# A change to a kernel

A Trainium2 kernel in Tile. Each change is traced through the code before it is run; then its result is given, and at the end why.

## The inputs

From the reference program:

~~~python
D_MODEL = 1024
BATCH = 1
SEQ = 1024
DEPTH = 1
CHUNK = 64
D_PLE = 256
N_MIXERS = 4
D_GROUP = D_MODEL // N_MIXERS
D_MIX = N_MIXERS * D_GROUP
HEAD_DIM = 64
N_GROUP_HEADS = D_GROUP // HEAD_DIM
GMLP_BLOCK = 128
DN_CONV = 4
RW_DECAY_LORA = 64
RW_AAA_LORA = 64
RW_GATE_LORA = 128
RW_LNX_EPS = 64e-5
CONF_CONV = 31
D_FF = 256 * round(8 * D_MODEL / (3 * 256))
FFN_CONV = 3
NORM_EPS = 1e-6
LN_EPS = 1e-5
A_COLS = 2 * D_GROUP
B_COLS = 4 * D_GROUP + 2 * N_GROUP_HEADS
C_COLS = 3 * D_GROUP + RW_DECAY_LORA + RW_AAA_LORA + RW_GATE_LORA
D_COLS = 2 * D_GROUP
D_IN = A_COLS + B_COLS + C_COLS + D_COLS
kernel_name = 'hybrid_parallel_group_streaming_encoder'
_first_inputs = setup_inputs
_narrow_inputs = setup_inputs
~~~

The reference program's inputs, by name, type and shape:

~~~text
x: float32 [1, 1024, 1024]
p: float32 [1, 1, 1024, 256]
norm_mix_g: float32 [1, 1024]
w_in: float32 [1, 1024, 3080]
gmlp_v_g: float32 [1, 256]
gmlp_v_b: float32 [1, 256]
gmlp_w_s: float32 [1, 4, 128, 128]
gmlp_b_s: float32 [1, 4, 128]
dn_conv_w: float32 [1, 4, 768]
dn_a_log: float32 [1, 4]
dn_dt_bias: float32 [1, 4]
dn_o_g: float32 [1, 64]
rw_mu: float32 [1, 1024]
rw_w0: float32 [1, 256]
rw_w2: float32 [1, 64, 256]
rw_a0: float32 [1, 256]
rw_a2: float32 [1, 64, 256]
rw_g2: float32 [1, 128, 256]
rw_k_k: float32 [1, 256]
rw_k_a: float32 [1, 256]
rw_r_k: float32 [1, 4, 64]
rw_lnx_g: float32 [1, 256]
rw_lnx_b: float32 [1, 256]
cf_conv_w: float32 [1, 31, 256]
cf_conv_b: float32 [1, 256]
cf_ln_g: float32 [1, 256]
cf_ln_b: float32 [1, 256]
w_out: float32 [1, 1024, 1024]
norm_ffn_g: float32 [1, 1024]
w_ffn_gate: float32 [1, 1024, 2816]
w_ffn_up: float32 [1, 1024, 2816]
ffn_conv_w: float32 [1, 3, 2816]
w_ffn_down: float32 [1, 2816, 1024]
norm_ple_g: float32 [1, 1024]
w_ple_gate: float32 [1, 1024, 1024]
w_ple_proj: float32 [1, 256, 1024]
final_norm_g: float32 [1024]
~~~

## The kernel

This version passes the check below. Parts that the changes do not touch are left out, as marked.

~~~python
from contextlib import ExitStack
import numpy as np
import concourse.bass as bass
import concourse.tile as tile
from concourse import bacc, mybir
from concourse.bass_utils import run_bass_kernel_spmd
from concourse.masks import make_identity
F32 = mybir.dt.float32
F32R = mybir.dt.float32r
BF16 = mybir.dt.bfloat16
AF = mybir.ActivationFunctionType
ALU = mybir.AluOpType
AX = mybir.AxisListType
PSUM = bass.MemoryType.PSUM
P = 128
S = 1024
D = 1024
NT = S // P
KD = D // P
G = 256
H = 4
NFF = 22
RES = float(np.exp(-0.5))
NEG = -1.0e30
PRM = [("dnw", 24), ("dnog", 1), ("mu", 8), ("w0", 2), ("a0", 2),
       ("kk", 2), ("ka", 2), ("rk", 2), ("lnxg", 2), ("lnxb", 2), ("cfw", 62), ("cfb", 2), ("cflg", 2),
       ("cflb", 2), ("ffw", 66), ("alog", 4), ("dtb", 4)]
OFF = {}
# ... lines 29 to 32 left out
NPRM = _o
def layout(i):
    a = {k: np.asarray(v) for k, v in i.items()}
    f = np.ascontiguousarray
    def col(v):
        return v.reshape(-1, P).T
    def tap(w):
        return np.concatenate([col(w[j]) for j in range(w.shape[0])], 1)
    def tiles(w):
        k, n = w.shape
        return f(w.reshape(k // P, P, n // P, P).transpose(2, 1, 0, 3))
    m = lambda n: a[n][0]
    parts = {
        "dnw": tap(m("dn_conv_w")), "dnog": np.tile(m("dn_o_g"), 2)[:, None], "mu": col(m("rw_mu")),
# ... lines 47 to 51 left out
    }
    win = m("w_in")
    b0, c0, d0 = 512, 512 + 1032, 512 + 1032 + 1024
    cols = np.concatenate([win[:, 0:256], win[:, b0:b0 + 1024], win[:, c0:c0 + 1024], win[:, d0:d0 + 512]], 1)
    wv = np.concatenate([win[:, 256:512], win[:, b0 + 1024:b0 + 1032]], 1)
    pos = np.arange(P)
    same = (pos[:, None] // 64) == (pos[None, :] // 64)
# ... lines 59 to 64 left out
    return {
        "x": f(a["x"].reshape(S, D)),
        "p": f(a["p"].reshape(S, 256)),
        "prm": f(np.concatenate([parts[n].reshape(P, c) for n, c in PRM], 1)),
        "win": tiles(cols).reshape(22, P, KD * P),
        "wv": f(wv.reshape(KD, P, 264).transpose(1, 0, 2)),
        "ws": f(m("gmlp_w_s").transpose(2, 0, 1)),
        "bs": f(np.repeat(bs.transpose(1, 0, 2)[:, None], 64, 1).reshape(P, 2, P)),
        "rows": f(np.concatenate([m("gmlp_v_g"), m("gmlp_v_b"), a["final_norm_g"], m("norm_mix_g"), m("norm_ffn_g"),
# ... lines 74 to 84 left out
class Net:
    def __init__(self, tc, ins, out, dbg=None):
        self.tc, self.nc, self.i, self.out, self.dbg = tc, tc.nc, ins, out, dbg or {}
    def dump(self, name, t):
        if name in self.dbg:
            shape = tuple(int(v) for v in t.shape)
            o = self.nc.dram_tensor("dbg_" + name, shape, F32, kind="ExternalOutput").ap()
            self.nc.sync.dma_start(out=o, in_=t)
    def prm(self, name, j=0, n=1):
        return self.prmt[:, OFF[name] + j:OFF[name] + j + n]
    def split(self, raw, tag, shape, bufs, pool, eng=None):
        hi = pool.tile(shape, F32R, name=tag + "h", tag=tag + "h", bufs=bufs)
        lo = pool.tile(shape, F32R, name=tag + "l", tag=tag + "l", bufs=bufs)
        self.nc.scalar.copy(out=hi, in_=raw)
        (eng or self.nc.vector).tensor_sub(out=lo, in0=raw, in1=hi.bitcast(F32))
        return hi, lo
    def top(self):
        return self.tc.high_priority(offset=1000000)
    def load_w(self, src, width=1024, tag="w", bufs=2, pool=None, rawbufs=2):
        pool = pool or self.wp
        with self.top():
            raw = self.wp.tile([P, width], F32, name="raw", tag="raw", bufs=rawbufs)
            self.nc.sync.dma_start(out=raw, in_=src)
            return self.split(raw, tag, [P, width], bufs, pool, self.lo_eng)
    def rsqrt(self, out, ss, scale, eps):
        nc = self.nc
        nc.scalar.activation(out=out, in_=ss, func=AF.Sqrt, scale=scale, bias=self.eps[eps])
        nc.vector.reciprocal(out=out, in_=out)
    def mm3(self, out, lh, ll, rh, rl, start, stop):
        mm = self.nc.tensor.matmul
        mm(out, lh, rh, start=start, stop=False)
        mm(out, lh, rl, start=False, stop=False)
        mm(out, ll, rh, start=False, stop=stop)
    def norm_tile(self, t, xt, g, xn, hT, k=None):
        nc = self.nc
        hh, hl = hT[t // 4]
        ts = slice(t % 4 * P, t % 4 * P + P)
        st = self.small.tile([P, 2], F32, name="nst", tag="nst", bufs=4)
        nc.scalar.activation(out=xn, in_=xt, func=AF.Square, accum_out=st[:, 0:1])
        self.rsqrt(st[:, 1:2], st[:, 0:1], 1.0 / D, 1e-6)
        nc.vector.scalar_tensor_tensor(out=xn, in0=xt, scalar=st[:, 1:2], in1=g, op0=ALU.mult, op1=ALU.mult)
        for k4 in range(2):
            pt = self.mps(k)
            for q in range(4):
                c = k4 * 4 + q
                nc.tensor.transpose(pt[:, q * P:(q + 1) * P], xn[:, c * P:(c + 1) * P], self.ident)
            ks = slice(k4 * 4, k4 * 4 + 4)
            pv = pt.rearrange("p (k s) -> p k s", s=P)
            nc.scalar.copy(out=hh[:, ks, ts], in_=pv)
            nc.vector.tensor_tensor(out=hl[:, ks, ts], in0=pv, in1=hh[:, ks, ts].bitcast(F32), op=ALU.subtract)
    def gain(self, tile, off):
        self.nc.sync.dma_start(out=tile, in_=self.i["rows"][0, off:off + D].partition_broadcast(P))
        return tile
    def proj(self, w, hT, half, k=None):
        wh, wl = w
        hh, hl = hT[half]
        ps = self.mps(k)
        for c in range(KD):
            ks = slice(c * P, (c + 1) * P)
            self.mm3(ps, wh[:, ks], wl[:, ks], hh[:, c], hl[:, c], c == 0, c == KD - 1)
        return ps
    def taps(self, y, ps, half, ws, tails):
        nc = self.nc
        V = nc.vector
        n = len(ws) - 1
        yh = y[:, half * 512:half * 512 + 512]
        nc.scalar.activation(out=yh, in_=ps, func=AF.Identity, scale=ws[0])
        if half == 0:
            tails.append(self.small.tile([P, 3], F32, name="tail", tag="tail", bufs=4))
            V.tensor_copy(out=tails[0][:, 0:n], in_=ps[:, 512 - n:512])
        for j in range(1, n + 1):
            V.scalar_tensor_tensor(out=yh[:, j:], in0=ps[:, 0:512 - j], scalar=ws[j], in1=yh[:, j:], op0=ALU.mult, op1=ALU.add)
            if half == 1:
                V.scalar_tensor_tensor(out=yh[:, 0:j], in0=tails[0][:, n - j:n], scalar=ws[j], in1=yh[:, 0:j],
                                       op0=ALU.mult, op1=ALU.add)
    def invert(self, pool, A, Lsign):
        nc = self.nc
        X, tmp = pool("X"), pool("Xt")
        nc.vector.memset(X, 0.0)
        nc.vector.memset(X.rearrange("p a b -> p (a b)")[:, 0::33], 1.0)
        tf = tmp.rearrange("p a b -> p (a b)")
        op = ALU.subtract if Lsign > 0 else ALU.add
        for j in range(31):
            n, m = 31 - j, j + 1
            t3 = tf[:, 0:n * m].rearrange("p (a b) -> p a b", b=m)
            cuts = [0, n // 2, n] if n >= 4 else [0, n]
            parts = [slice(a, b) for a, b in zip(cuts, cuts[1:])]
            for q in parts:
                k = q.stop - q.start
                nc.vector.tensor_tensor(out=t3[:, q], in0=A[:, j + 1 + q.start:j + 1 + q.stop, j:j + 1].broadcast_to([P, k, m]),
                                        in1=X[:, j:j + 1, 0:m].broadcast_to([P, k, m]), op=ALU.mult)
            for q in parts:
                rows = slice(j + 1 + q.start, j + 1 + q.stop)
                nc.vector.tensor_tensor(out=X[:, rows, 0:m], in0=X[:, rows, 0:m], in1=t3[:, q], op=op)
        return X
    def body(self):
        tc, nc, I = self.tc, self.nc, self.i
        ex = ExitStack()
        cp = ex.enter_context(tc.tile_pool(name="cp", bufs=1))
        self.lo_eng = nc.gpsimd
        self.ident = cp.tile([P, P], F32, name="ident")
        make_identity(nc, self.ident)
        self.prmt = cp.tile([P, NPRM], F32, name="prmt")
        cst = cp.tile([P, 448], F32, name="cst")
        nc.scalar.dma_start(out=self.prmt, in_=I["prm"])
        nc.scalar.dma_start(out=cst, in_=I["cst"][:, 0:448])
        self.incl, self.same = cst[:, 0:P], cst[:, P:2 * P]
        self.m3 = cst[:, 2 * P:].rearrange("p (k i) -> p k i", k=3)
        self.id64 = cp.tile([P, 64], F32, name="id64")
        nc.vector.tensor_copy(out=self.id64[0:64], in_=self.ident[0:64, 0:64])
        nc.vector.tensor_copy(out=self.id64[64:128], in_=self.ident[64:128, 64:128])
        self.eps = {}
        for v in (1e-6, 1e-5, 64e-5):
            e = cp.tile([P, 1], F32, name=f"eps{len(self.eps)}")
            nc.vector.memset(e, v)
            self.eps[v] = e
        dr = ex.enter_context(tc.tile_pool(name="dr", bufs=1, space=bass.MemoryType.DRAM))
        dt = lambda n, k: dr.tile([P, 2 * k, S], F32, name=n)
        self.d_oa, self.d_ob, self.d_od = dt("d_oa", 1), dt("d_ob", 1), dt("d_od", 1)
        self.d_sg, self.d_c = dt("d_sg", 1), dt("d_c", 7)
        self.d_v = dr.tile([P, NT, G], F32, name="d_v")
        self.d_qe = dr.tile([P, NT, G], F32, name="d_qe")
        self.d_at = dr.tile([P, NT, G], F32, name="d_at")
        self.rot = 0
        self.psm = ex.enter_context(tc.tile_pool(name="psm", bufs=1, space=PSUM))
        self.small = ex.enter_context(tc.tile_pool(name="small", bufs=1))
        self.sdec = self.small.tile([P, 2, 16], F32, name="sdec")
        with ExitStack() as e2:
            with tc.tile_pool(name="hp", bufs=1, side="right") as hp:
                hh, hl = hp.tile([P, KD, S], F32R, name="hTh"), hp.tile([P, KD, S], F32R, name="hTl")
                self.hT = [(hh[:, :, j * 512:j * 512 + 512], hl[:, :, j * 512:j * 512 + 512]) for j in range(2)]
                self.phase1(e2)
        right = lambda n: ex.enter_context(tc.tile_pool(name=n, bufs=1, side="right"))
        self.h = right("op").tile([P, NT, D], F32, name="h")
        self.wp = right("wp2")
        self.wo = right("wo")
        self.wout_early()
        self.fh = right("fh")
        self.hT = [(self.fh.tile([P, KD, 512], F32R, name="fhT0h"), self.fh.tile([P, KD, 512], F32R, name="fhT0l"))]
        with ExitStack() as e2:
            self.phase2(e2)
        with ExitStack() as e2:
            self.ffn(e2)
        ex.close()
    def mps(self, k=None):
        self.rot += 1
        k = k or "abch"[self.rot % 4]
        return self.psm.tile([P, 512], F32, name="mps", tag="ps" + k, bufs=2)
    def phase1(self, ex):
        tc, nc, I = self.tc, self.nc, self.i
        self.wp = ex.enter_context(tc.tile_pool(name="wp", bufs=1))
        mixp = ex.enter_context(tc.tile_pool(name="mixp", bufs=1))
        with ExitStack() as e:
            bq = e.enter_context(tc.tile_pool(name="bq", bufs=1))
            self.negb, self.identb = bq.tile([P, 64], BF16, name="negb"), bq.tile([P, P], BF16, name="identb")
            nc.vector.tensor_copy(out=self.identb, in_=self.ident)
            with tc.tile_pool(name="qp", bufs=1) as qp:
                with tc.tile_pool(name="ar", bufs=1) as ar:
                    self.ar = ar
                    self.at = lambda name, shape=None, dt=F32: ar.tile(shape or [P, S], dt, name=name, tag="a", bufs=7)
                    self.dt = lambda name, shape=None, dt=F32: ar.tile(shape or [P, S], dt, name=name, tag="d", bufs=6)
                    g = self.gain(self.dt("ng"), 1536)
                    def norm(t):
                        xt = self.at("xt")
                        nc.sync.dma_start(out=xt, in_=I["x"][t * P:(t + 1) * P, :])
                        self.norm_tile(t, xt, g, self.at("nxn"), self.hT, "bc"[t % 2])
                    gls = self.conformer_in(norm)
                    negf = self.dt("negf", [P, 64])
                    nc.sync.dma_start(out=negf, in_=I["cst"][:, 448:512])
                    nc.gpsimd.tensor_copy(out=self.negb, in_=negf)
                    base = tc.cur_priority
                    tc.cur_priority = base + 5000
                    ys = self.conformer_conv(gls)
                    tc.cur_priority = base
                    self.vproj(bq)
                    self.gmlp()
                    self.deltanet_prep(bq, qp, lambda: self.conformer_out(ys))
                    B = self.deltanet_pass1(bq)
                    self.deltanet_gates()
            with tc.tile_pool(name="p2", bufs=1) as self.p2:
                B["S"] = self.p2.tile([P, 2, 64], F32, name="bS", tag="bS", bufs=4)
                nc.vector.memset(B["S"], 0.0)
                bd = self.make_bd(self.p2, "b", ("T", "M", "A", "K", "E", "S"), 2)
                self.deltanet_tiles(B, bd)
        mix = self.rwkv_in(mixp)
        ar2 = ex.enter_context(tc.tile_pool(name="ar2", bufs=1))
        self.ar = ar2
        self.at2 = lambda name: ar2.tile([P, S], F32, name=name, tag="a2", bufs=13)
        self.rwkv_prep(mix)
    def wout_early(self):
        tc, nc, I = self.tc, self.nc, self.i
        for t in range(NT):
            nc.sync.dma_start(out=self.h[:, t, :], in_=I["x"][t * P:(t + 1) * P, :])
        self.base = tc.cur_priority
        tc.cur_priority = self.base + 100000
        for ms in ((3, 0), (1,)):
            w = [self.wout_load(m) for m in ms]
            for t in range(NT):
                ofs = []
                for m in ms:
                    of = self.wo.tile([P, 2, P], F32, name="oaf", tag="oaf", bufs=2)
                    nc.sync.dma_start(out=of, in_=(self.d_oa, self.d_ob, None, self.d_od)[m][:, :, t * P:(t + 1) * P])
                    ofs.append(of)
                for _ in self.wout_tile(t, ofs, w):
                    pass
        tc.cur_priority = self.base
    def phase2(self, ex):
        tc, nc, I = self.tc, self.nc, self.i
        base = self.base
        ip = ex.enter_context(tc.tile_pool(name="ip", bufs=1))
        with tc.tile_pool(name="p1c", bufs=1) as self.p1:
            C = self.rwkv_pass1(ip)
        self.p2 = ex.enter_context(tc.tile_pool(name="p2c", bufs=1))
        C["S"] = self.p2.tile([P, 2, 64], F32, name="rS", tag="rS", bufs=4)
        nc.vector.memset(C["S"], 0.0)
        tc.cur_priority = base + 110000
        w = self.wout_load(2)
        self.fg = self.gain(self.fh.tile([P, D], F32, name="ng", tag="ng", bufs=1), 2560)
        tc.cur_priority = base + 2000
        bd = self.make_bd(self.p2, "s", ("T", "M", "A3", "K", "K2", "E", "S"), 2)
        def after(t, oc):
            yield from self.wout_tile(t, [oc], [w])
            if t < 4:
                self.fnorm(t)
        self.rwkv_tiles(C, bd, after)
        tc.cur_priority = base + 200000
    def fnorm(self, t):
        self.norm_tile(t, self.h[:, t, :], self.fg, self.wo.tile([P, D], F32, name="nxn", tag="nxn", bufs=1), self.hT, "h")
    def wout_load(self, m):
        return [self.load_w(self.i["wout"][2 * m + k], bufs=4) for k in range(2)]
    def wout_tile(self, t, ofs, ws):
        nc = self.nc
        with self.top():
            os = [self.split(of, "osp", [P, 2, P], 3, self.wo) for of in ofs]
        for half in range(2):
            cs = slice(half * 512, half * 512 + 512)
            ps = self.mps("h")
            n = 2 * len(ofs)
            for j in range(n):
                (oh, ol), w = os[j // 2], ws[j // 2][j % 2]
                self.mm3(ps, oh[:, j % 2, :], ol[:, j % 2, :], w[0][:, cs], w[1][:, cs], j == 0, j == n - 1)
            nc.vector.tensor_tensor(out=self.h[:, t, cs], in0=ps, in1=self.h[:, t, cs], op=ALU.add)
            yield
    def vproj(self, bq):
        nc, I = self.nc, self.i
        self.ba = bq.tile([P, NT, 8], F32, name="ba")
        self.vtok = []
        ws = []
        for k0, n in ((0, 3), (3, 3), (6, 2)):
            with self.top():
                raw = self.at("wvr", [P, n, 264])
                nc.sync.dma_start(out=raw, in_=I["wv"][:, k0:k0 + n, :])
                hi, lo = self.at("wvh", [P, n, 264], F32R), self.at("wvl", [P, n, 264], F32R)
                nc.scalar.copy(out=hi, in_=raw)
                nc.gpsimd.tensor_sub(out=lo, in0=raw, in1=hi.bitcast(F32))
            ws += [(hi[:, j, :], lo[:, j, :]) for j in range(n)]
        for t in range(NT):
            ts = slice(t % 4 * P, t % 4 * P + P)
            hh, hl = self.hT[t // 4]
            if t % 4 == 0:
                v_tok = self.at("v_tok", [P, 4, G])
                self.vtok.append(v_tok)
            ps = self.mps()
            for k in range(KD):
                self.mm3(ps[:, 0:264], hh[:, k, ts], hl[:, k, ts], ws[k][0], ws[k][1], k == 0, k == KD - 1)
            with self.top():
                nc.scalar.activation(out=v_tok[:, t % 4, :], in_=ps[:, 0:256], func=AF.Gelu_apprx_tanh)
                nc.vector.tensor_copy(out=self.ba[:, t, :], in_=ps[:, 256:264])
    def layernorm_tok(self, pool, x, groups, width, eps, out):
        nc = self.nc
        st = pool.tile([P, groups, 6], F32, name="lnst", tag="lnst", bufs=2)
        mv = pool.tile([P, groups, 2], F32, name="lnmv", tag="lnmv", bufs=2)
        for g in range(groups):
            nc.vector.bn_stats(out=st[:, g, :], in_=x[:, g, :])
        for g in range(groups):
            nc.vector.bn_aggr(out=mv[:, g, :], in_=st[:, g, :])
        rs = pool.tile([P, groups], F32, name="lnrs", tag="lnrs", bufs=2)
        self.rsqrt(rs, mv[:, :, 1], 1.0, eps)
        for g in range(groups):
            nc.vector.tensor_scalar(out=out[:, g, :], in0=x[:, g, :], scalar1=mv[:, g, 0:1], scalar2=rs[:, g:g + 1],
                                    op0=ALU.subtract, op1=ALU.mult)
    def gmlp(self):
        tc, nc, I = self.tc, self.nc, self.i
        u = [self.at(f"u{c}") for c in range(2)]
        for c in range(2):
            w = self.load_w(I["win"][c])
            for half in range(2):
                ps = self.proj(w, self.hT, half)
                with self.top():
                    nc.scalar.activation(out=u[c][:, half * 512:half * 512 + 512], in_=ps, func=AF.Gelu_apprx_tanh)
        rows = self.at("grows", [P, 512])
        nc.sync.dma_start(out=rows, in_=I["rows"][0, 0:512].partition_broadcast(P))
        ws = self.at("gws", [P, H, P])
        nc.sync.dma_start(out=ws, in_=I["ws"])
        nc.gpsimd.memset(ws[64:128, :, 0:64], 0.0)
        bs = self.at("gbs", [P, 2, P])
        nc.sync.dma_start(out=bs, in_=I["bs"])
        v_tok = []
        for j in range(2):
            v = self.vtok[j]
            v_tok.append(v)
            self.layernorm_tok(self.ar, v, 4, G, 1e-5, v)
            nc.gpsimd.tensor_tensor(out=v, in0=v, in1=rows[:, None, 0:256].broadcast_to([P, 4, G]), op=ALU.mult)
            nc.gpsimd.tensor_tensor(out=v, in0=v, in1=rows[:, None, 256:512].broadcast_to([P, 4, G]), op=ALU.add)
        for pr in range(2):
            for half in range(2):
                ps = self.mps()
                for q in range(4):
                    for hp in range(2):
                        h = 2 * pr + hp
                        nc.tensor.matmul(ps[64 * hp:64 * hp + 64, q * P:(q + 1) * P], v_tok[half][:, q, h * 64:(h + 1) * 64],
                                         ws[:, h, :], start=True, stop=True)
                cs = slice(half * 512, half * 512 + 512)
                t1 = self.dt("gt", [P, 4, P])
                nc.vector.tensor_tensor(out=t1, in0=ps.rearrange("p (n i) -> p n i", i=P),
                                        in1=bs[:, pr:pr + 1, :].broadcast_to([P, 4, P]), op=ALU.add)
                nc.vector.tensor_tensor(out=u[pr][:, cs], in0=u[pr][:, cs], in1=t1.rearrange("p n i -> p (n i)"), op=ALU.mult)
            nc.sync.dma_start(out=self.d_oa[:, pr, :], in_=u[pr])
            if "oa" in self.dbg and pr == 0:
                self.dmp = self.nc.dram_tensor("dbg_oa", (P, 2, S), F32, kind="ExternalOutput").ap()
            if "oa" in self.dbg:
                nc.sync.dma_start(out=self.dmp[:, pr, :], in_=u[pr])
    def conformer_in(self, norm):
        tc, nc, I = self.tc, self.nc, self.i
        with self.top():
            for t in range(4):
                norm(t)
        y = []
        for c in range(2):
            w2, w1 = self.load_w(I["win"][18 + 2 + c]), self.load_w(I["win"][18 + c])
            gl = self.dt("csg")
            y.append(gl)
            for half in range(2):
                hs = slice(half * 512, half * 512 + 512)
                z2 = self.proj(w2, self.hT, half, "ah"[half])
                if c == 0 and half == 0:
                    norm(4)
                    norm(5)
                z1 = self.proj(w1, self.hT, half, "ah"[half])
                if c == 0 and half == 0:
                    norm(6)
                    norm(7)
                with self.top():
                    nc.scalar.activation(out=gl[:, hs], in_=z2, func=AF.Sigmoid)
                    nc.vector.tensor_tensor(out=gl[:, hs], in0=z1, in1=gl[:, hs], op=ALU.mult)
        return y
    def conformer_conv(self, gls):
        nc, I = self.nc, self.i
        y = []
        for c, gl in enumerate(gls):
            yc = self.dt("cy")
            nc.scalar.activation(out=yc, in_=gl, func=AF.Identity, scale=self.prm("cfw", 60 + c), bias=self.prm("cfb", c))
            for j in range(29, -1, -1):
                sh = 30 - j
                nc.vector.scalar_tensor_tensor(out=yc[:, sh:], in0=gl[:, 0:S - sh], scalar=self.prm("cfw", 2 * j + c),
                                               in1=yc[:, sh:], op0=ALU.mult, op1=ALU.add)
            y.append(yc)
        return y
    def conformer_out(self, y):
        nc, I = self.nc, self.i
        yt = []
        for t2 in range(4):
            ps = self.mps("a")
            for a in range(2):
                t = 2 * t2 + a
                for c in range(2):
                    nc.tensor.transpose(ps[:, a * 256 + c * P:a * 256 + (c + 1) * P], y[c][:, t * P:(t + 1) * P], self.ident)
            yt.append(self.dt("cyt", [P, 2, G]))
            self.layernorm_tok(self.ar, ps.rearrange("p (a g) -> p a g", a=2), 2, G, 1e-5, yt[-1])
        for c in range(2):
            o = self.dt("cod")
            for half in range(2):
                ps = self.mps("a")
                for q in range(4):
                    t = half * 4 + q
                    nc.tensor.transpose(ps[:, q * P:(q + 1) * P], yt[t // 2][:, t % 2, c * P:(c + 1) * P], self.ident)
                cs = slice(half * 512, half * 512 + 512)
                nc.scalar.activation(out=o[:, cs], in_=ps, func=AF.Silu, scale=self.prm("cflg", c), bias=self.prm("cflb", c))
            nc.sync.dma_start(out=self.d_od[:, c, :], in_=o)
            if "od" in self.dbg and c == 0:
                self.dmpd = self.nc.dram_tensor("dbg_od", (P, 2, S), F32, kind="ExternalOutput").ap()
            if "od" in self.dbg:
                nc.sync.dma_start(out=self.dmpd[:, c, :], in_=o)
    def deltanet_prep(self, bp, qp, between):
        tc, nc, I = self.tc, self.nc, self.i
        V, A, PO = nc.vector, nc.scalar, nc.gpsimd
        sc = bp.tile([P, 10, 32], F32, name="bsc")
        self.bsc = sc
        beta, nbeta, gr, Gc, nG, eG, beG, edk, tmp, tmp2 = [sc[:, j, :] for j in range(10)]
        v3 = lambda s: s.rearrange("p (t h) -> p t h", h=H)
        A.activation(out=v3(beta), in_=self.ba[:, :, 0:4], func=AF.Sigmoid)
        V.tensor_scalar(out=nbeta, in0=beta, scalar1=-1.0, scalar2=None, op0=ALU.mult)
        V.tensor_tensor(out=v3(gr), in0=self.ba[:, :, 4:8], in1=self.prm("dtb", 0, 4)[:, None, :].broadcast_to([P, NT, H]),
                        op=ALU.add)
        A.activation(out=tmp, in_=gr, func=AF.Abs)
        A.activation(out=tmp, in_=tmp, func=AF.Exp, scale=-1.0)
        A.activation(out=tmp, in_=tmp, func=AF.Ln, bias=1.0)
        V.scalar_tensor_tensor(out=gr, in0=gr, scalar=0.0, in1=tmp, op0=ALU.max, op1=ALU.add)
        ea = bp.tile([P, H], F32, name="ea")
        A.activation(out=ea, in_=self.prm("alog", 0, 4), func=AF.Exp)
        V.scalar_tensor_tensor(out=v3(gr), in0=v3(gr), scalar=-1.0, in1=ea[:, None, :].broadcast_to([P, NT, H]),
                               op0=ALU.mult, op1=ALU.mult)
        pg = self.mps()
        nc.tensor.matmul(pg[:, 0:32], self.incl, gr, start=True, stop=True)
        V.tensor_copy(out=Gc, in_=pg[:, 0:32])
        pg2 = self.mps()
        nc.tensor.matmul(pg2[:, 0:32], self.same, gr, start=True, stop=True)
        V.tensor_tensor(out=tmp2, in0=pg2[:, 0:32], in1=Gc, op=ALU.subtract)
        A.activation(out=edk, in_=tmp2, func=AF.Exp)
        V.tensor_scalar(out=nG, in0=Gc, scalar1=-1.0, scalar2=None, op0=ALU.mult)
        A.activation(out=eG, in_=Gc, func=AF.Exp)
        V.tensor_tensor(out=beG, in0=eG, in1=beta, op=ALU.mult)
        pe = self.mps()
        for pr in range(2):
            for t in range(NT):
                j = (pr * NT + t) * 2
                for hp in range(2):
                    nc.tensor.matmul(pe[64 * hp:64 * hp + 64, j:j + 2],
                                     v3(gr)[:, t, 2 * pr + hp:2 * pr + hp + 1].broadcast_to([P, 64]),
                                     self.same[:, 0:P:64], start=True, stop=True)
        self.egl = bp.tile([P, 2, NT, 2], F32, name="egl")
        A.activation(out=self.egl.rearrange("p a b c -> p (a b c)"), in_=pe[:, 0:32], func=AF.Exp)
        self.qt = [qp.tile([P, 4, G], F32, name=f"qt{j}") for j in range(2)]
        self.kt = [bp.tile([P, 4, G], F32, name=f"kt{j}") for j in range(2)]
        self.brs = bp.tile([P, NT, 8], F32, name="brs")
        ss = bp.tile([P, NT, 8], F32, name="bss")
        for c in range(6):
            w = self.load_w(I["win"][2 + c])
            y = self.at("by")
            tails = []
            for half in range(2):
                ps = self.proj(w, self.hT, half)
                with self.top():
                    self.taps(y, ps, half, [self.prm("dnw", j * 6 + c) for j in range(3, -1, -1)], tails)
            with self.top():
                A.activation(out=y, in_=y, func=AF.Silu)
            if c == 4:
                between()
            dst = (self.qt, self.kt, None)[c // 2]
            cc = slice((c % 2) * P, (c % 2) * P + P)
            if c >= 4:
                vt = self.at("bvt")
            for t4 in range(2):
                ps = self.mps()
                for q in range(4):
                    t = t4 * 4 + q
                    nc.tensor.transpose(ps[:, q * P:(q + 1) * P], y[:, t * P:(t + 1) * P], self.ident)
                pv = ps.rearrange("p (t c) -> p t c", c=P)
                if c < 4:
                    A.copy(out=dst[t4][:, :, cc], in_=pv)
                    sq = self.at("bsq", [P, 512])
                    A.activation(out=sq, in_=ps, func=AF.Square)
                    V.reduce_sum(out=ss[:, t4 * 4:t4 * 4 + 4, 2 * c:2 * c + 2],
                                 in_=sq.rearrange("p (t h d) -> p t h d", h=2, d=64), axis=AX.X)
                else:
                    A.copy(out=vt[:, t4 * 512:(t4 + 1) * 512], in_=ps)
            if c >= 4:
                nc.sync.dma_start(out=self.d_v[:, :, cc], in_=vt.rearrange("p (t c) -> p t c", c=P))
        rs = self.brs
        self.rsqrt(rs, ss, 1.0, 1e-6)
        V.tensor_scalar(out=rs[:, :, 0:4], in0=rs[:, :, 0:4], scalar1=0.125, scalar2=None, op0=ALU.mult)
    def deltanet_gates(self):
        nc, I = self.nc, self.i
        A, PO = nc.scalar, nc.gpsimd
        for c in range(2):
            w = self.load_w(I["win"][2 + 6 + c])
            sg = self.at("bsg")
            for half in range(2):
                ps = self.proj(w, self.hT, half)
                with self.top():
                    A.activation(out=sg[:, half * 512:half * 512 + 512], in_=ps, func=AF.Silu)
            PO.tensor_scalar(out=sg, in0=sg, scalar1=self.prm("dnog"), scalar2=0.0, op0=ALU.mult, op1=ALU.add)
            nc.sync.dma_start(out=self.d_sg[:, c, :], in_=sg)
    def deltanet_pass1(self, ip):
        tc, nc, I = self.tc, self.nc, self.i
        V, A, PO = nc.vector, nc.scalar, nc.gpsimd
        beta, nbeta, gr, Gc, nG, eG, beG, edk, tmp, tmp2 = [self.bsc[:, j, :] for j in range(10)]
        fl = lambda x: x.rearrange("p a b -> p (a b)")
        inv = lambda n: self.dt(n, [P, 32, 32])
        Cd = inv("Cd")
        Mo = ip.tile([P, 32, 32], F32, name="Mo", tag="Mo", bufs=1)
# ... lines 566 to 609 left out
        bt = ip.tile([P, 32], F32, name="bt")
        V.transpose(out=bt, in_=beta)
        V.tensor_tensor(out=Cs, in0=Cs, in1=bt[:, :, None].broadcast_to([P, 32, 32]), op=ALU.mult)
        X = self.invert(inv, Cs, 1)
        Tc = ip.tile([P, 32, 32], F32, name="Tc")
        V.transpose(out=fl(Tc), in_=fl(X))
        return {"Mo": Mo, "Tc": Tc}
    def pipeline(self, *stages):
        n = len(stages)
        for i in range(NT + n - 1):
            live = [stages[k](i - k) for k in range(n - 1, -1, -1) if 0 <= i - k < NT]
            while live:
                live = [g for g in live if next(g, self) is not self]
    def deltanet_tiles(self, st, bds):
        nc = self.nc
        V, A, PO = nc.vector, nc.scalar, nc.gpsimd
# ... lines 626 to 629 left out
        def pre(t):
# ... lines 631 to 636 left out
            x["q"] = bp.tile([P, 2, P], F32, name="bqeT2", tag="qeT2", bufs=2)
            nc.sync.dma_start(out=x["q"].rearrange("p a b -> p (a b)"), in_=self.d_qe[:, t, :])
            vt = bp.tile([P, H, 64], F32, name="bv", tag="bv", bufs=2)
            nc.sync.dma_start(out=vt.rearrange("p h d -> p (h d)"), in_=self.d_v[:, t, :])
            x["sg"] = bp.tile([P, 2, P], F32, name="bsgt", tag="bsgt", bufs=3)
# ... lines 642 to 645 left out
            R = x["R"] = bp.tile([P, H, 2, 64], F32, name="bR", tag="R", bufs=3)
# ... lines 647 to 653 left out
            x["eI"] = bp.tile([P, 2, 2, 64], F32, name="beI", tag="eI", bufs=2)
            PO.tensor_tensor(out=x["eI"], in0=self.id64[:, None, None, :].broadcast_to([P, 2, 2, 64]),
                             in1=self.egl[:, :, t, :, None].broadcast_to([P, 2, 2, 64]), op=ALU.mult)
        def slv(t):
# ... lines 658 to 660 left out
            W, U = x["WU"][:, :, 0, :], x["WU"][:, :, 1, :]
# ... lines 662 to 670 left out
            x["Q"] = bp.tile([P, 2, P], F32, name="bQ", tag="Q", bufs=2)
# ... lines 672 to 676 left out
        def fin(t):
            x = live.pop(t)
            po = yield from self.state_chain("bS", st, x, None)
            ob = bp.tile([P, G], F32, name="bob", tag="ob", bufs=1)
            sm = bp.tile([P, 2, H], F32, name="bst", tag="bst", bufs=2)
# ... lines 682 to 685 left out
            on = bp.tile([P, H, 64], F32, name="bon", tag="on", bufs=1)
# ... lines 687 to 692 left out
            of = bp.tile([P, 2, P], F32, name="bof", tag="of", bufs=2)
# ... lines 694 to 697 left out
    def dump_tile(self, name, t, of):
        if name in self.dbg:
            if t == 0:
                self.dbg[name] = self.nc.dram_tensor("dbg_" + name, (P, 2, S), F32, kind="ExternalOutput").ap()
            self.nc.sync.dma_start(out=self.dbg[name][:, :, t * P:(t + 1) * P], in_=of)
    def state_inputs(self, tag, terms, scale):
# ... lines 704 to 711 left out
        Hs = self.p2.tile([P, 2, 2, 64], F32, name=tag, tag="Hs", bufs=2)
        if scale is None:
            nc.scalar.copy(out=Hs, in_=pH[:, 0:2])
        else:
            nc.vector.tensor_tensor(out=Hs, in0=pH[:, 0:2], in1=scale.rearrange("p r c -> p c r")[:, :, :, None].broadcast_to([P, 2, 2, 64]),
                                    op=ALU.mult)
        return Hs
    def read_local(self, x, pairs):
        nc = self.nc
        po = self.mps("b")
        for h in range(H):
            for n, (at, val) in enumerate(pairs):
                nc.tensor.matmul(po[:, h * 64:h * 64 + 64], at[:, h, :], val[:, h, :], start=n == 0, stop=n == len(pairs) - 1)
        x["o"] = self.p2.tile([P, G], F32, name="oloc", tag="oloc", bufs=2)
        nc.scalar.copy(out=x["o"], in_=po[:, 0:256])
    def state_chain(self, tag, st, x, scale):
        nc = self.nc
        V = nc.vector
        S0, Sb, Hs = st["S"], x["S"], x["Hs"]
        for c in range(2):
# ... lines 732 to 737 left out
            S1 = self.p2.tile([P, 2, 64], F32, name=tag, tag=tag, bufs=4)
            if scale is None:
                V.tensor_tensor(out=S1, in0=pS[:, 0:P].rearrange("p (a b) -> p a b", a=2), in1=Hs[:, c], op=ALU.add)
            else:
                for pr in range(2):
                    V.scalar_tensor_tensor(out=S1[:, pr, :], in0=pS[:, pr * 64:pr * 64 + 64], scalar=scale[:, pr, c:c + 1],
# ... lines 744 to 756 left out
    def rwkv_in(self, pool):
        tc, nc, I = self.tc, self.nc, self.i
        V, A = nc.vector, nc.scalar
        omu = pool.tile([P, 8], F32, name="omu")
        V.tensor_scalar(out=omu, in0=self.prm("mu", 0, 8), scalar1=-1.0, scalar2=1.0, op0=ALU.mult, op1=ALU.add)
        mix = {}
        for c in (6, 7, 0, 2, 4, 1, 3, 5):
            out = pool.tile([P, S], F32, name=f"mix{c}")
            w = self.load_w(I["win"][10 + c])
            tails = []
            for half in range(2):
                ps = self.proj(w, self.hT, half, "h")
                with self.top():
                    self.taps(out, ps, half, [omu[:, c:c + 1], self.prm("mu", c)], tails)
            mix[c] = out
        return mix
    def rwkv_prep(self, mix):
        tc, nc, I = self.tc, self.nc, self.i
        V, A, PO = nc.vector, nc.scalar, nc.gpsimd
        c3 = lambda x: x.rearrange("p (n s) -> p n s", s=64)
        wa2 = self.ar.tile([P, 2, G], F32, name="wa2")
# ... lines 778 to 780 left out
        g2 = self.ar.tile([P, G], F32, name="g2")
        nc.sync.dma_start(out=g2, in_=I["g2"])
        reset = self.ar.tile([P, S], F32, name="reset")
# ... lines 784 to 788 left out
        def lora(wt, x, c, ev):
            for half in range(2):
                cs = slice(half * 512, half * 512 + 512)
                ps = self.mps("a")
                nc.tensor.matmul(ps, wt[:, c * P:(c + 1) * P], x[:, cs], start=True, stop=True)
                with self.top():
                    ev(ps, cs)
        spill = lambda j, c, x: nc.sync.dma_start(out=self.d_c[:, 2 * j + c, :], in_=x)
        CC = range(2)
        r, k, v = [mix[c] for c in CC], [mix[2 + c] for c in CC], [mix[4 + c] for c in CC]
        sw, a, kk, cs, d1 = ([self.at2(n) for c in CC] for n in ("rsw", "ra", "rkk", "rcs", "rd1"))
        rn = self.ar.tile([P, 2, NT, 2], F32, name="rrn")
# ... lines 801 to 815 left out
        s16 = self.ar.tile([P, 2, 16], F32, name="rs16")
        oka = self.ar.tile([P, 2], F32, name="oka")
# ... lines 818 to 866 left out
    def rwkv_pass1(self, ip):
        tc, nc, I = self.tc, self.nc, self.i
        V, A, PO = nc.vector, nc.scalar, nc.gpsimd
        inv = lambda n: self.p1.tile([P, 32, 32], F32, name=n, tag="inv", bufs=4)
        Cd = inv("rCd")
        Mo = ip.tile([P, 32, 32], F32, name="rMo", tag="Mo", bufs=1)
        for t in range(NT):
            ts = slice(t * P, (t + 1) * P)
            ab = self.p1.tile([P, 2, 2, P], F32, name="rab", tag="rab", bufs=2)
            nc.sync.dma_start(out=ab.rearrange("p a b s -> p (a b) s"), in_=self.d_c[:, 0:4, ts])
            LT = self.p1.tile([P, H, 64], F32, name="LT", tag="LT", bufs=2)
# ... lines 878 to 888 left out
        X = self.invert(inv, Cs, -1)
        Tc = ip.tile([P, 32, 32], F32, name="rTc")
        V.transpose(out=fl(Tc), in_=fl(X))
        return {"Mo": Mo, "Tc": Tc}
    def rwkv_tiles(self, st, bds, after):
        nc = self.nc
        V, A, PO = nc.vector, nc.scalar, nc.gpsimd
# ... lines 896 to 899 left out
        def pre(t):
            x = live[t] = {k: v[t % len(v)] for k, v in bds.items()}
            ts = slice(t * P, (t + 1) * P)
            cin = sp.tile([P, 5, 2, P], F32, name="rcin", tag="rcin", bufs=2)
            nc.sync.dma_start(out=cin.rearrange("p a b s -> p (a b) s"), in_=self.d_c[:, 0:10, ts])
            x["cg"] = sp.tile([P, 2, 2, P], F32, name="rcg", tag="rcg", bufs=2)
            nc.sync.dma_start(out=x["cg"].rearrange("p a b s -> p (a b) s"), in_=self.d_c[:, 10:14, ts])
            aT, bT, rT, kT, vT = [cin[:, j] for j in range(5)]
            R = x["R"] = sp.tile([P, H, 2, 64], F32, name="rR", tag="R", bufs=3)
            Vt = x["V"] = sp.tile([P, H, 64], F32, name="rVt", tag="bv", bufs=2)
# ... lines 910 to 941 left out
            x["Q"] = sp.tile([P, 2, P], F32, name="rQ", tag="Q", bufs=3)
            PO.tensor_scalar(out=x["Q"], in0=rT, scalar1=1.0, scalar2=0.0, op0=ALU.mult, op1=ALU.add)
        def slv(t):
# ... lines 945 to 947 left out
            W, U = x["WU"][:, :, 0, :], x["WU"][:, :, 1, :]
# ... lines 949 to 963 left out
        def fin(t):
# ... lines 965 to 971 left out
            of = sp.tile([P, 2, P], F32, name="rof", tag="of", bufs=2)
# ... lines 973 to 980 left out
    def solve(self, pool, x, coef):
        nc = self.nc
        T, M, R = x["T"], x["M"], x["R"]
# ... lines 984 to 986 left out
        Y1 = pool.tile([P, H, P], F32, name="sY1", tag="sY1", bufs=1)
# ... lines 988 to 992 left out
        Y2 = pool.tile([P, H, P], F32, name="sY2", tag="R", bufs=3)
        if coef is None:
            nc.scalar.copy(out=Y2.rearrange("p a b -> p (a b)"), in_=pZ)
        else:
            nc.vector.tensor_tensor(out=Y2, in0=pZ.rearrange("p (a b) -> p a b", a=H),
                                    in1=coef[:, :, None].broadcast_to([P, H, P]), op=ALU.mult)
# ... lines 999 to 1002 left out
        x["WU"] = pool.tile([P, H, 2, 64], F32, name="sWU", tag="sWU", bufs=1)
        nc.vector.tensor_tensor(out=x["WU"].rearrange("p a b c -> p (a b c)"), in0=pU, in1=Y1.rearrange("p a b -> p (a b)"), op=ALU.add)
        yield
    def compact(self, Cd, Mo, LT, t):
        PO = self.nc.gpsimd
        for b in range(4):
            bs = slice(32 * b, 32 * b + 32)
            o = 32 * (b % 2)
            PO.tensor_scalar(out=Cd[bs, :, 4 * t:4 * t + 4].rearrange("p i u -> p u i"), in0=LT[bs, :, o:o + 32],
                             scalar1=1.0, scalar2=0.0, op0=ALU.mult, op1=ALU.add)
        for c in range(2):
            PO.tensor_scalar(out=Mo[64 * c:64 * c + 32, 4 * t:4 * t + 4, :], in0=LT[64 * c:64 * c + 32, :, 32:64],
                             scalar1=1.0, scalar2=0.0, op0=ALU.mult, op1=ALU.add)
    def expand(self, T, M, Tc, Mo, t):
        PO = self.nc.gpsimd
        us = slice(4 * t, 4 * t + 4)
        for b in range(4):
            bs = slice(32 * b, 32 * b + 32)
            PO.tensor_scalar(out=T[bs, :, bs], in0=Tc[bs, :, us].rearrange("p i u -> p u i"), scalar1=1.0, scalar2=0.0,
                             op0=ALU.mult, op1=ALU.add)
        for c in range(2):
            PO.tensor_scalar(out=M[64 * c:64 * c + 32, :, 64 * c + 32:64 * c + 64], in0=Mo[64 * c:64 * c + 32, us, :],
                             scalar1=1.0, scalar2=0.0, op0=ALU.mult, op1=ALU.add)
    def make_bd(self, pool, pre, names, n_):
        bd = {}
        for n in names:
            sh = [P, 3, H, P] if n == "A3" else [P, H, P] if n in "TMA" else [P, 2, 2, P] if n in "ES" else [P, H, 2, 64]
            bd[n] = [pool.tile(sh, F32, name=f"{pre}bd{n}{j}") for j in range(1 if pre == "s" and n == "S" else n_)]
            for x in bd[n]:
                self.nc.gpsimd.memset(x, 0.0)
        return bd
    def ffn(self, ex):
        tc, nc, I = self.tc, self.nc, self.i
        V, A = nc.vector, nc.scalar
        f1 = ex.enter_context(tc.tile_pool(name="fh1", bufs=1))
        self.hT.append((f1.tile([P, KD, 512], F32R, name="fhT1h"), f1.tile([P, KD, 512], F32R, name="fhT1l")))
        fp = ex.enter_context(tc.tile_pool(name="fp", bufs=1))
        work = lambda n, sh=None: fp.tile(sh or [P, S], F32, name=n, tag="fy", bufs=3)
        for t in range(4, NT):
            self.fnorm(t)
        NG = 2
        for f0 in range(0, NFF, NG):
            fs = range(f0, f0 + NG)
            ys, wgs, wus, tails, gs = {}, {}, {}, {}, []
            def one(f, half):
                if half == 0:
                    ys[f], tails[f] = work("fy"), []
                    wgs[f], wus[f] = self.load_w(I["wg"][f], bufs=4), self.load_w(I["wu"][f], bufs=4)
                y = ys[f]
                hs = slice(half * 512, half * 512 + 512)
                pg = self.proj(wgs[f], self.hT, half, "a" if f0 == 0 and half == 0 else None)
                self.taps(y, pg, half, [self.prm("ffw", j * NFF + f) for j in (2, 1, 0)], tails[f])
                A.activation(out=y[:, hs], in_=y[:, hs], func=AF.Silu)
                pu = self.proj(wus[f], self.hT, half, "a" if f0 == 0 and half == 0 else None)
                V.tensor_tensor(out=y[:, hs], in0=pu, in1=y[:, hs], op=ALU.mult)
            if f0 == 0:
                for half in range(2):
                    for f in fs:
                        one(f, half)
            else:
                for f in fs:
                    for half in range(2):
                        one(f, half)
            for f in fs:
                gs.append(self.split(ys[f], "fg", [P, S], 3, fp))
            wds = [self.load_w(I["wd"][f], tag="wd", bufs=2, pool=fp) for f in fs]
            if f0 + NG == NFF:
                self.gain(self.fg, 3584)
                wpg = [self.load_w(I["wpg"][0, k2], bufs=4) for k2 in range(4)]
            for t in range(NT):
                ts = slice(t * P, (t + 1) * P)
# ... lines 1074 to 1081 left out
        self.dump("h2", self.h)
        wp2 = [self.load_w(I["wpp"][c], tag="wd", bufs=2, pool=fp) for c in range(2)]
        for half in range(2):
            cs = slice(half * 512, half * 512 + 512)
            if half == 0:
                ws = wpg
            else:
                ws = [self.load_w(I["wpg"][half, k2], tag="fg", bufs=3, pool=fp) for k2 in range(3)]
                ws.append(self.load_w(I["wpg"][half, 3], bufs=4))
                self.gain(self.fg, 512)
            for t in range(NT):
                ts = slice(t * P, (t + 1) * P)
                pin = self.wo.tile([P, 2, P], F32, name="pin", tag="oaf", bufs=2)
# ... lines 1095 to 1098 left out
                ph, pl = [self.wo.tile([P, 2, P], F32R, name=n, tag=n, bufs=3) for n in ("osph", "ospl")]
# ... lines 1100 to 1105 left out
                for k in range(KD):
                    w = ws[k // 2]
                    ks = slice((k % 2) * 512, (k % 2) * 512 + 512)
                    self.mm3(pg, hh[:, k, tl], hl[:, k, tl], w[0][:, ks], w[1][:, ks], k == 0, k == KD - 1)
# ... lines 1110 to 1115 left out
                if half == 1:
                    ot = work("fot")
                    st = self.small.tile([P, 2], F32, name="fst", tag="nst", bufs=4)
# ... lines 1119 to 1122 left out
def build(nc, ins, dbg=None):
    aps = {n: nc.dram_tensor("in_" + n, a.shape, mybir.dt.from_np(a.dtype), kind="ExternalInput").ap() for n, a in ins.items()}
    out = nc.dram_tensor("out_0", (S, D), F32, kind="ExternalOutput").ap()
    with tile.TileContext(nc) as tc:
        Net(tc, aps, out, dbg).body()
def kernel(**inputs):
    ins = layout(inputs)
    nc = bacc.Bacc("TRN2", target_bir_lowering=False, num_devices=1)
    build(nc, ins)
    r = run_bass_kernel_spmd(nc, [{"in_" + n: a for n, a in ins.items()}], core_ids=[0])
    return r.results[0]["out_0"].reshape(1, S, D)
~~~

## The check

Each version is built for the chip and then run in the instruction-level simulator with its race detector on. The run must end, and the outputs must be finite and agree with the reference within bounds. A version can fail by a data race, a semaphore race, a deadlock, NaN or inf, wrong values, a read of memory that it has not written, or a refusal by the build. The simulator fills memory that was never written with NaN and refuses most reads of bytes that still belong to an earlier tile. Tile gives a tile its slot at its first write; tiles of one tag take their slots in the order in which the code first writes them, while other ready work may be reordered; a deadlock over slots is found when the kernel is built.

## Change 1, to the kernel above

~~~diff
--- before.py
+++ after.py
@@ -243,12 +243,12 @@
                     self.ar = ar
                     self.at = lambda name, shape=None, dt=F32: ar.tile(shape or [P, S], dt, name=name, tag="a", bufs=7)
                     self.dt = lambda name, shape=None, dt=F32: ar.tile(shape or [P, S], dt, name=name, tag="d", bufs=6)
-                    g = self.gain(self.dt("ng"), 1536)
+                    g = self.dt("ng")
                     def norm(t):
                         xt = self.at("xt")
                         nc.sync.dma_start(out=xt, in_=I["x"][t * P:(t + 1) * P, :])
                         self.norm_tile(t, xt, g, self.at("nxn"), self.hT, "bc"[t % 2])
-                    gls = self.conformer_in(norm)
+                    gls = self.conformer_in(norm, g)
                     negf = self.dt("negf", [P, 64])
                     nc.sync.dma_start(out=negf, in_=I["cst"][:, 448:512])
                     nc.gpsimd.tensor_copy(out=self.negb, in_=negf)
@@ -404,14 +404,19 @@
                 self.dmp = self.nc.dram_tensor("dbg_oa", (P, 2, S), F32, kind="ExternalOutput").ap()
             if "oa" in self.dbg:
                 nc.sync.dma_start(out=self.dmp[:, pr, :], in_=u[pr])
-    def conformer_in(self, norm):
+    def conformer_in(self, norm, g):
         tc, nc, I = self.tc, self.nc, self.i
-        with self.top():
+        ws = []
+        with self.tc.high_priority(offset=2000000):
             for t in range(4):
                 norm(t)
+                if t == 0:
+                    self.gain(g, 1536)
+                if t in (2, 3):
+                    ws.append(self.load_w(I["win"][20 if t == 2 else 18]))
         y = []
         for c in range(2):
-            w2, w1 = self.load_w(I["win"][18 + 2 + c]), self.load_w(I["win"][18 + c])
+            w2, w1 = ws if c == 0 else (self.load_w(I["win"][18 + 2 + c]), self.load_w(I["win"][18 + c]))
             gl = self.dt("csg")
             y.append(gl)
             for half in range(2):
~~~

### Trace

1. The diff, hunk by hunk.
   - Hunk 1, phase1: `g = self.gain(self.dt("ng"), 1536)` becomes `g = self.dt("ng")`. The tile is [128, 1024] F32, pool `ar`, tag "d", bufs 6. The DMA that filled it leaves this line. The call becomes `self.conformer_in(norm, g)`.
   - Hunk 2, signature: `def conformer_in(self, norm, g)`.
   - Hunk 2, first loop: `self.top()` becomes `high_priority(offset=2000000)`. After `norm(t)`, t == 0 calls `self.gain(g, 1536)`; t == 2 and t == 3 load win[20] and win[18] into `ws` (tags "raw", "wh", "wl", two slots each).
   - Hunk 2, c loop: for c == 0 the pair comes from `ws`; for c == 1 it is loaded as before.

2. Weight indices. The old line at c = 0 loaded `18 + 2 + 0 = 20` as w2, then 18 as w1. The new loop appends 20 at t = 2 and 18 at t = 3, so `w2, w1 = ws` gives w2 = 20 and w1 = 18. At c = 1 the loads are 21 and 19, as before. The mapping agrees.

3. Weight slots. Can the earlier loads starve on "raw" or "w"? Each `load_w` first writes one raw, one wh and one wl. The two early loads take slots 0 and 1 of each tag, and nothing earlier uses pool `wp`. The raws release after the ScalarE copy and the GpSimd subtraction. The third load (win[21]) needs the slot of win[20], whose last readers are the c = 0 projections `proj(w2, self.hT, half, "ah"[half])` at half 0 and half 1. Those come before win[21] in program order and depend only on the load of win[20] itself, hT and PSUM slots. No cycle arises here.

4. Engines and memory of the early loads. `nc.scalar.copy` and `tensor_sub` on `self.lo_eng`, which is GpSimd, act on SBUF tiles only, and each load has the shape [128, 1024] as before. There is no new operand form, and no pool grows because tags and bufs are unchanged. This step finds nothing.

5. Priorities. `load_w` opens its own `self.top()` with offset 1000000 inside the 2000000 block. Priority ranks ready instructions only; an instruction whose data dependencies are unmet is not made ready by it. The ranking alone can therefore neither supply nor remove a dependency.

6. Slots of tag "a", 7 of them. In the loop each `norm(t)` creates `xt` and `nxn`, in the old order. The added loads use `wp` rather than `ar`, so the order of first writes in "a" is unchanged.

7. Now `g`, the moved write. Who fills it before its first read? The only writer of `ng` is `self.gain(g, 1536)`, which issues `self.nc.sync.dma_start(out=tile, in_=self.i["rows"][0, off:off + D].partition_broadcast(P))`. `self.dt("ng")` by itself only names a tile and writes no bytes; the tile takes its slot at its first write.

8. The loop by hand, t = 0. The first statement is `norm(t)`. It does the DMA into xt, then `norm_tile(0, xt, g, ...)`: the Square into xn with `accum_out=st[:, 0:1]`, the rsqrt into `st[:, 1:2]`, then `nc.vector.scalar_tensor_tensor(out=xn, in0=xt, scalar=st[:, 1:2], in1=g, op0=ALU.mult, op1=ALU.mult)`. This reads all 1024 columns of `g` on 128 partitions. Only after `norm(0)` returns does `if t == 0: self.gain(g, 1536)` run. At that read, `g` has had zero writes.

9. Could dependency tracking place the DMA before the read all the same? Dependencies are derived from the access history in the order the code traces the instructions. The VectorE read is traced first and the DMA write second, so the pair is a write after read: the DMA must follow the read. High priority cannot reverse that edge. If the read were free to float, it would still have no producer to wait on.

10. Could the slot hold something harmless? `ng` is the first tile of tag "d" in pool `ar`; the next ones, `csg`, are written after it. No earlier line writes that region as `ng`. Memory that was never written is filled with NaN in the simulator, and the rows with `norm_mix_g` do not reach it until afterwards. The first multiplication therefore consumes unwritten bytes, and `xn` would feed the transposes and hT columns 0 to 127.

11. Trips t = 1 to 3, and norm(4) to norm(7). Here the DMA at t = 0 is traced earlier, so each read of `g` is an ordinary read after write with a producer, and those trips are correct. The values are also the intended ones: offset 1536 is the same as before. Only the first trip is broken.

12. Which kind of failure comes first? The candidates are a refused read of unwritten memory, NaN further on, or a scheduling stop because the read precedes the tile's first write and hence its slot. The read itself happens before any NaN could travel to an output, so the read check is met before a NaN check. The exact reaction of the builder to a read that precedes the first write is not shown in the printed lines, so a stop at build time remains a lesser possibility. Does the read race with the later DMA? The write-after-read edge orders them, which rules out a data race.

13. Left-out lines: the deciding code (`gain`, `norm_tile`, `conformer_in` and the `norm` closure) is all printed, so nothing unseen is needed.

14. Weighing. The weight prefetch, the indices, the slots and the priorities hold. The moved gain load comes one call too late: `norm(0)` reads `ng` before `self.gain(g, 1536)` has been issued, on every schedule. The forecast is a failure by a read of memory never written; NaN in an output, or a stop in the build over the unplaced tile, ranks below it.

Verdict before the run: it reads memory that it has not written, or goes out of bounds (chance of passing: 3 in 100).

### Result

The version read memory that it had not written, or went out of bounds.

~~~text
RuntimeError: Attempt to read data for sbuf tensor ng_116 (id: 18) accessed memory that's uninitialized
~~~

## Trying a fix

Steps 7, 8 and 10 found this fault. The message names `ng_116`, the tile `g` from `self.dt("ng")`, read uninitialized in `norm(0)` before `self.gain(g, 1536)`. A repair must trace the gain DMA before `norm_tile` reads it; placing it in `norm`, behind the first `xt` DMA, keeps the load order the change wanted.

~~~diff
--- before.py
+++ after.py
@@ -248,6 +248,8 @@
                         xt = self.at("xt")
                         nc.sync.dma_start(out=xt, in_=I["x"][t * P:(t + 1) * P, :])
+                        if t == 0:
+                            self.gain(g, 1536)
                         self.norm_tile(t, xt, g, self.at("nxn"), self.hT, "bc"[t % 2])
-                    gls = self.conformer_in(norm, g)
+                    gls = self.conformer_in(norm)
                     negf = self.dt("negf", [P, 64])
                     nc.sync.dma_start(out=negf, in_=I["cst"][:, 448:512])
@@ -405,5 +407,5 @@
             if "oa" in self.dbg:
                 nc.sync.dma_start(out=self.dmp[:, pr, :], in_=u[pr])
-    def conformer_in(self, norm, g):
+    def conformer_in(self, norm):
         tc, nc, I = self.tc, self.nc, self.i
         ws = []
@@ -411,6 +413,4 @@
             for t in range(4):
                 norm(t)
-                if t == 0:
-                    self.gain(g, 1536)
                 if t in (2, 3):
                     ws.append(self.load_w(I["win"][20 if t == 2 else 18]))
~~~

The DMA into `g` is now traced before every `scalar_tensor_tensor` that reads it, so `norm(0)` waits for its data and later calls read the same values. It stays inside the 2000000 block and remains the first write of tag "d". No tile or slot is added. The remaining risk is the first exercise of `load_w` nesting its own priority block, or a slot order that the first fault hid; both look small. Chance of passing: 93 in 100.

The patched version passed the check.

The pass confirms that tracing the gain DMA inside `norm` at t == 0 cures the fault; the patched version was not run on a chip. It adds no order beyond the true dependency and gives up only the place after `norm(0)`. The forecast called the nested priority block a "first exercise", yet the failing version already had it and its build went through. Dropping the parameter `g` was not tested alone.

## Why change 1 failed

Dependencies follow the order in which the code traces accesses: a read traced before the tile's only write gets no producer, and the later DMA can only be ordered behind it. That a read of never-written bytes is refused comes from the check. Before the change, the fill stood in the line that made the tile, ahead of each `norm(t)`. On a chip (not run) the failing order would multiply the first 128 tokens by whatever bytes the slot held.

The trace in hindsight. The forecast was right, and by the right cause. Step 8 decided it, and step 9 closed the way out by tracing order. Step 12 left open "a stop at build time" as a guess about the builder; the result settles it, since the build went through and the simulator refused the read. The weight order, slots and priorities of steps 2 to 6 are borne out, because the patched version keeps the early loads of win[20] and win[18] and the 2000000 offset and passes.

To carry over. When a change splits a tile's creation from the DMA that fills it, check that the fill is traced before the first read of the tile, the read in a loop's first trip included; a raised priority does not move a write ahead of a read traced earlier.
